# A change to a kernel

A Trainium2 kernel in Tile for eight cores. Each change is traced through the code before it is run; then its result is given, and at the end why.

## The inputs

From the reference program:

~~~python
D_MODEL = 2048
BATCH = 1
SEQ = 512
DEPTH = 1
CHUNK = 64
Q_BLOCK = 128
SB_HEADS = 8
SB_HEAD_DIM = 128
SB_WIDTH = SB_HEADS * SB_HEAD_DIM
SGU_GROUPS = 8
SGU_GROUP_DIM = 128
SGU_WIDTH = SGU_GROUPS * SGU_GROUP_DIM
SGU_LEN = 128
D_FF = 4 * D_MODEL
IN_COLS = 3 * SB_WIDTH + 2 * SGU_WIDTH + 2 * D_MODEL
EPS = 1e-6
kernel_name = "hybrid_stickbreak_sgu_block"
_drawn_inputs = setup_float32
def setup_float32(seed: int = 0) -> dict:
    key = jax.random.key(0)
    ks = jax.random.split(key, 16)
    f32 = jnp.float32
    nrm = lambda k, shape, s: jax.random.normal(k, shape, f32) * s
    return {
        "x": nrm(ks[0], (BATCH, SEQ, D_MODEL), 1.0),
        "g_mix": 1.0 + nrm(ks[1], (DEPTH, D_MODEL), 0.05),
        "w_in": nrm(ks[2], (DEPTH, D_MODEL, IN_COLS), D_MODEL ** -0.5),
        "g_q": 1.0 + nrm(ks[3], (DEPTH, SB_HEADS, SB_HEAD_DIM), 0.05),
        "g_k": 1.0 + nrm(ks[4], (DEPTH, SB_HEADS, SB_HEAD_DIM), 0.05),
        "sgu_ln_g": 1.0 + nrm(ks[5], (DEPTH, SGU_WIDTH), 0.05),
        "sgu_ln_b": nrm(ks[6], (DEPTH, SGU_WIDTH), 0.02),
        "w_spatial": nrm(ks[7], (DEPTH, SGU_GROUPS, SGU_LEN, SGU_LEN), SGU_LEN ** -0.5),
        "b_spatial": 1.0 + nrm(ks[8], (DEPTH, SGU_GROUPS, SGU_LEN), 0.05),
        "w_oa": nrm(ks[9], (DEPTH, SB_WIDTH, D_MODEL), SB_WIDTH ** -0.5),
        "w_ob": nrm(ks[10], (DEPTH, SGU_WIDTH, D_MODEL), SGU_WIDTH ** -0.5),
        "w_out": nrm(ks[11], (DEPTH, D_MODEL, D_MODEL), D_MODEL ** -0.5),
        "g_ff": 1.0 + nrm(ks[12], (DEPTH, D_MODEL), 0.05),
        "w_ff1": nrm(ks[13], (DEPTH, D_MODEL, D_FF), D_MODEL ** -0.5),
        "w_ff2": nrm(ks[14], (DEPTH, D_FF, D_MODEL), D_FF ** -0.5),
    }
def setup_float32(seed=0):
    import zlib
    import numpy as np
    out = dict(_drawn_inputs(seed))
    spreads = {}
    factors = {'g_q': 7.947, 'g_k': 7.617, 'sgu_ln_g': 3.799, 'sgu_ln_b': 8.0, 'b_spatial': 3.626}
    for name, (base, spread) in spreads.items():
        noise = np.random.default_rng([zlib.crc32(name.encode()), seed]).standard_normal(out[name].shape)
        drawn = base * np.exp(spread * noise) if base else spread * noise
        out[name] = __import__('jax').numpy.asarray(drawn.astype(out[name].dtype))
    for name, factor in factors.items():
        out[name] = (out[name] * factor).astype(out[name].dtype)
    return out
def setup_inputs():
    return {k: jnp.asarray(v).astype(jnp.bfloat16) for k, v in setup_float32(0).items()}
~~~

## The kernel

This version passes the check below.

~~~python
import concourse.bass as bass
from concourse import mybir
BF = mybir.dt.bfloat16
F32 = mybir.dt.float32
ALU = mybir.AluOpType
ACT = mybir.ActivationFunctionType
CORES = ("core_a", "core_b", "hbm")
GROUPS = [list(range(8))]
EPS = 1e-6
NEG = -30000.0
def input_shard_spec():
    return {
        "x": (None, None, CORES),
        "g_mix": (None, CORES),
        "g_q": (None, CORES, None),
        "g_k": (None, CORES, None),
        "sgu_ln_g": (None, CORES),
        "sgu_ln_b": (None, CORES),
        "w_spatial": (None, CORES, None, None),
        "b_spatial": (None, CORES, None),
        "w_oa": (None, None, CORES),
        "w_ob": (None, None, CORES),
        "w_out": (None, None, CORES),
        "g_ff": (None, CORES),
        "w_ff1": (None, None, CORES),
        "w_ff2": (None, None, CORES),
    }
def kernel(tc, ins, outs):
    nc = tc.nc
    PE, V, S, G, SP = nc.tensor, nc.vector, nc.scalar, nc.gpsimd, nc.sync
    out = outs[0]
    x = ins["x"]
    ET = mybir.EngineType
    DEP = mybir.DependencyInfo(mybir.DependencyClass.Sync, mybir.DependencyReason.DATA)
    with (
        tc.sbuf_pool(name="const", bufs=1) as cp,
        tc.sbuf_pool(name="acts", bufs=1) as ap_,
        tc.sbuf_pool(name="tmp", bufs=4) as tp,
        tc.psum_pool(name="mm", bufs=4) as mmp,
        tc.psum_pool(name="zz", bufs=2) as zzp,
        tc.psum_pool(name="sm", bufs=2) as smp,
        tc.manual_schedule(engines={ET.PE, ET.Activation, ET.DVE, ET.SP}),
    ):
        last = {}
        T = {}
        waiting = []
        def defer(n, fn):
            waiting.append([n, fn])
        def MM(*a, **k):
            last["pe"] = PE.matmul(*a, **k)
            for w in waiting:
                w[0] -= 1
            while waiting and waiting[0][0] <= 0:
                waiting.pop(0)[1]()
        def TR(*a):
            last["pe"] = PE.transpose(*a)
        def mm(dt=F32, shape=None):
            return mmp.tile(shape or [128, 512], dt, name="mm", tag="mm")
        def sm(shape, dt=F32):
            return smp.tile(shape, dt, name="sm", tag="sm")
        def A(i, shape, name):
            return ap_.tile(shape, BF, name=name, tag=f"A{i}")
        xo = ap_.tile([128, 4, 256], BF, name="xo")
        S.dma_start(out=xo[:], in_=x[0].rearrange("(t p) c -> p t c", p=128))
        pid = SP.partition_id()
        w_in = ins["w_in"]
        sp_loads = []
        def load_win(tile, c0, col, n):
            for kh in range(2):
                d = SP.dma_start(
                    out=tile[:, kh * 8:(kh + 1) * 8, c0:c0 + n],
                    in_=w_in[0, kh * 1024:(kh + 1) * 1024, bass.ds(pid * n + col, n)].rearrange("(k p) c -> p k c", p=128),
                )
                sp_loads.append(d)
        stag = cp.tile([128, 128], BF, name="stag")
        stag2 = cp.tile([128, 128], BF, name="stag2")
        zer = cp.tile([128, 512], BF, name="zer")
        V.memset(stag[:], 0.0)
        V.memset(zer[:], 0.0)
        S.dma_start(out=stag[0:2, :], in_=ins["g_mix"][0, :].rearrange("(k p) -> k p", p=128))
        S.preload_act_table_set("gelu_and_others")
        onesf = cp.tile([128, 128], F32, name="onesf")
        V.memset(onesf[:], 1.0)
        identf = cp.tile([128, 128], F32, name="identf")
        G.affine_select(out=identf[:], in_=onesf[:], compare_op=ALU.is_equal, fill=0.0, base=0, pattern=[[-1, 128]], channel_multiplier=1)
        ident = cp.tile([128, 128], BF, name="ident")
        V.tensor_copy(ident[:], identf[:])
        mhalf = cp.tile([128, 4], F32, name="mhalf")
        V.memset(mhalf[:], -0.5)
        V.memset(stag2[:], 0.0)
        w_ga = A(4, [128, 16, 256], "w_ga")
        w_vv = A(5, [128, 16, 256], "w_vv")
        w_qk = A(6, [128, 16, 256], "w_qk")
        w_gb = A(7, [128, 16, 256], "w_gb")
        w_u = ap_.tile([128, 16, 128], BF, name="w_u", tag="G0")
        load_win(w_ga, 0, 5120, 256)
        def load_rest(behind):
            first = len(sp_loads)
            load_win(w_qk, 0, 0, 128)
            load_win(w_qk, 128, 1024, 128)
            load_win(w_vv, 0, 2048, 128)
            load_win(w_vv, 128, 4096, 128)
            load_win(w_u, 0, 3072, 128)
            load_win(w_gb, 0, 7168, 256)
            tc.add_manual_dep(sp_loads[first].ins, behind.ins.name, DEP, reason="the x exchange goes first")
        wsp = cp.tile([128, 128], BF, name="wsp")
        rows = cp.tile([1, 1, 128], BF, name="rows")
        def load_small():
            G.dma_start(out=stag2[0:1, :], in_=ins["g_q"][0, :, :])
            G.dma_start(out=stag2[1:2, :], in_=ins["g_k"][0, :, :])
            G.dma_start(out=stag2[2:3, :], in_=ins["sgu_ln_g"][:, :])
            G.dma_start(out=stag2[3:5, :], in_=ins["g_ff"][0, :].rearrange("(k p) -> k p", p=128))
            G.dma_start(out=wsp[:], in_=ins["w_spatial"][0, 0, :, :])
            G.dma_start(out=stag2[5:6, :], in_=ins["sgu_ln_b"][:, :])
            G.dma_start(out=rows[:, 0, :], in_=ins["b_spatial"][0, :, :])
        w_ab = ap_.tile([128, 2, 8, 256], BF, name="w_ab", tag="w_ab")
        w_ob, w_oa = w_ab[:, 0], w_ab[:, 1]
        w1 = [ap_.tile([128, 16, 256], BF, name=f"w1_{i}") for i in range(4)]
        w2 = [ap_.tile([128, 8, 2, 256], BF, name="w2_0")]
        queue = []
        def later(dst, src):
            queue.append((dst, src))
        def halves(tile, src, n):
            r = src.rearrange("(k p) c -> p k c", p=128)
            for kh in range(2):
                later(tile[:, kh * n:(kh + 1) * n, :], r[:, kh * n:(kh + 1) * n, :])
        later(w_ob, ins["w_ob"][0].rearrange("(k p) c -> p k c", p=128))
        later(w_oa, ins["w_oa"][0].rearrange("(k p) c -> p k c", p=128))
        def later_wo():
            T["w_o"] = ap_.tile([128, 16, 256], BF, name="w_o", tag="w_o")
            halves(T["w_o"], ins["w_out"][0], 8)
        for i in range(4):
            halves(w1[i], ins["w_ff1"][0, :, i * 256:(i + 1) * 256], 8)
        def later_w2(i):
            for j in range(2):
                later(w2[i][:, :, j, :], ins["w_ff2"][0].rearrange("(r f j p) c -> p f j r c", r=8, f=4, j=2, p=128)[:, i, j])
        def pace(n=1):
            for _ in range(n):
                if queue:
                    dst, src = queue.pop(0)
                    d = SP.dma_start(out=dst, in_=src)
                    tc.add_manual_dep(d.ins, last["pe"].ins.name, DEP, reason="pace the weight loads")
        pc = cp.tile([128, 2], F32, name="pc")
        pc2 = cp.tile([128, 8], F32, name="pc2")
        gq = cp.tile([128, 1], F32, name="gq")
        trif = cp.tile([128, 128], F32, name="trif")
        tri = cp.tile([128, 128], BF, name="tri")
        mneg = cp.tile([128, 256], BF, name="mneg")
        nones = cp.tile([128, 128], BF, name="nones")
        epsc = cp.tile([128, 1], F32, name="epsc")
        nident = cp.tile([128, 128], BF, name="nident")
        onesm = cp.tile([128, 128], BF, name="onesm")
        gk, lng, gff, nlnb = pc2[:, 1:2], pc2[:, 2:3], pc2[:, 3:5], pc2[:, 6:7]
        G.affine_select(out=trif[:], in_=onesf[:], compare_op=ALU.is_ge, fill=0.0, base=0, pattern=[[-1, 128]], channel_multiplier=1)
        def warmup(warm, n):
            for _ in range(n):
                PE.matmul(warm[:], zer[:, 0:128], zer[:], start=True, stop=True)
        def first_consts():
            warm = zzp.tile([128, 512], F32, name="warm", tag="zz")
            warmup(warm, 4)
            ps = sm([128, 128], BF)
            TR(ps[:], stag[:], ident[:])
            V.tensor_copy(pc[:], ps[:, 0:2])
        def more_consts():
            V.tensor_scalar(tri[:], trif[:], -1.0, None, ALU.mult)
            V.memset(mneg[:, 128:256], 0.0)
            V.tensor_scalar(mneg[:, 0:128], trif[:], NEG, None, ALU.mult)
            V.memset(epsc[:], EPS)
            V.memset(onesm[:], 1.0 / 128.0)
        cur = {}
        def open_group(outs_, n):
            cur["cm"] = tc.collective(replica_groups=GROUPS, shared_outs=outs_, sems=n)
            cur["cc"] = cur["cm"].__enter__()
            cur["i"] = 0
        def close_group():
            cur["cm"].__exit__(None, None, None)
        def allgather(dst, src):
            cc, i = cur["cc"], cur["i"]
            cur["i"] += 1
            cc.remote_dma_broadcast_einops(dst, src, remote_sem=cc.sems[i], repeat="R p f -> S p R f")
            cc.wait_inc(cc.sems[i], 16, acquire=[dst])
        xT = [A(2 + h, [128, 2, 8, 2, 128], f"xT{h}") for h in range(2)]
        x_snd = ap_.tile([128, 4, 2, 128], BF, name="x_snd")
        ssq = cp.tile([128, 4], F32, name="ssq")
        ssq_all = cp.tile([128, 8, 4], F32, name="ssq_all")
        r = cp.tile([128, 4], F32, name="r")
        rT = cp.tile([128, 512], F32, name="rT")
        def xk(h, k):
            return xT[h][:, :, k // 2, k % 2, :]
        def prep(tb):
            pt = mm(BF, [128, 2, 128])
            for m in range(2):
                TR(pt[:, m, :], xo[:, tb, m * 128:(m + 1) * 128], ident[:])
            d = V.tensor_tensor(x_snd[:, tb], pt[:], pc[:].unsqueeze(2).to_broadcast([128, 2, 128]), ALU.mult)
            allgather(xT[tb // 2][:, tb % 2].rearrange("p r m t -> p r (m t)"), x_snd[:, tb].rearrange("p m t -> p (m t)"))
            jk = tp.tile([128, 256], BF, name="jk0", tag="jk", bufs=2)
            S.activation(jk[:], xo[:, tb, :], ACT.Square, accum_out=ssq[:, tb:tb + 1])
            return d
        def stat():
            V.tensor_reduce(r[:], ssq_all[:].rearrange("p r t -> p t r"), mybir.AxisListType.X, ALU.add)
            V.tensor_scalar(r[:], r[:], 1.0 / 2048.0, EPS, ALU.mult, ALU.add)
            G.tensor_tensor(r[:], r[:], mhalf[:], ALU.pow)
        rd = [cp.tile([128, 2, 2, 128], BF, name=f"rd{h}") for h in range(2)]
        def rdiag(h):
            for b in range(2):
                rc = r[:, 2 * h + b:2 * h + b + 1]
                S.mul(rd[h][:, 0, b], nident[:], rc)
                V.scalar_tensor_tensor(rd[h][:, 1, b], nident[:], rc, rd[h][:, 0, b], ALU.mult, ALU.subtract)
        def rbc(h):
            ps = sm([128, 256])
            for part in range(2):
                MM(ps[:], nones[:], rd[h][:, part].rearrange("p a b -> p (a b)"), start=(part == 0), stop=(part == 1))
            V.tensor_copy(rT[:, hs(h)], ps[:])
        def hs(h):
            return slice(h * 256, h * 256 + 256)
        def rTb(h):
            return rT[:, hs(h)].unsqueeze(1).to_broadcast([128, 2, 256])
        def proj(ps, w, h, m):
            for k in range(16):
                MM(ps, w[:, k, m * 128:(m + 1) * 128], xk(h, k), start=(k == 0), stop=(k == 15))
        tga = ap_.tile([128, 2, 2, 256], F32, name="tga")
        tgb = ap_.tile([128, 2, 2, 256], F32, name="tgb")
        def gate_evac(ps, tg, h):
            V.tensor_tensor(tg[:, h], ps[:], rTb(h), ALU.mult)
        def gate_tanh(tg, h):
            S.activation(tg[:, h], tg[:, h], ACT.Tanh, scale=0.5)
        v_sb = ap_.tile([128, 4, 128], BF, name="v_sb")
        vg = ap_.tile([128, 4, 128], F32, name="vg")
        st = cp.tile([128, 4, 2], F32, name="st")
        def vv(tb):
            ps = mm(F32, [128, 256])
            for k in range(16):
                MM(ps[:], xT[tb // 2][:, tb % 2, k // 2, k % 2, :], w_vv[:, k, :], start=(k == 0), stop=(k == 15))
            S.mul(vg[:, tb, :], ps[:, 128:256], r[:, tb:tb + 1])
            V.tensor_scalar(v_sb[:, tb, :], ps[:, 0:128], r[:, tb:tb + 1], None, ALU.mult)
        def vgelu():
            for tb in range(4):
                S.activation(vg[:, tb, :], vg[:, tb, :], ACT.Gelu, accum_out=st[:, tb, 0:1])
                jk = tp.tile([128, 128], F32, name="jk", tag="jk", bufs=2)
                V.scalar_tensor_tensor(jk[:], vg[:, tb, :], 1.0, vg[:, tb, :], ALU.mult, ALU.mult, accum_out=st[:, tb, 1:2])
        st_all = cp.tile([128, 8, 8], F32, name="st_all")
        st4 = cp.tile([128, 4, 8], F32, name="st4")
        mom = cp.tile([128, 4, 2], F32, name="mom")
        rstd = cp.tile([128, 4], F32, name="rstd")
        vn = ap_.tile([128, 4, 128], BF, name="vn")
        def ln_exchange():
            allgather(st_all[:], st[:].rearrange("p a b -> p (a b)"))
        def ln_stats():
            V.tensor_tensor(st4[:], st_all[:, 0:4, :], st_all[:, 4:8, :], ALU.add)
            V.tensor_tensor(st4[:, 0:2, :], st4[:, 0:2, :], st4[:, 2:4, :], ALU.add)
            V.tensor_tensor(mom[:].rearrange("p a b -> p (a b)"), st4[:, 0, :], st4[:, 1, :], ALU.add)
            V.tensor_scalar(mom[:], mom[:], 1.0 / 1024.0, None, ALU.mult)
            V.tensor_tensor(rstd[:], mom[:, :, 0], mom[:, :, 0], ALU.mult)
            V.tensor_tensor(rstd[:], mom[:, :, 1], rstd[:], ALU.subtract)
            V.tensor_scalar(rstd[:], rstd[:], 0.0, EPS, ALU.max, ALU.add)
            G.tensor_tensor(rstd[:], rstd[:], mhalf[:], ALU.pow)
        def ln_apply():
            for tb in range(4):
                V.tensor_scalar(vn[:, tb, :], vg[:, tb, :], mom[:, tb, 0:1], rstd[:, tb:tb + 1], ALU.subtract, ALU.mult)
        wT = cp.tile([128, 128], BF, name="wT")
        bias2 = cp.tile([128, 128], F32, name="bias2")
        def spatial_consts():
            ps = sm([128, 128], BF)
            TR(ps[:], stag2[:], ident[:])
            V.tensor_copy(pc2[:], ps[:, 0:8])
            V.tensor_scalar(gq[:], pc2[:, 0:1], 128.0 ** -0.5, None, ALU.mult)
            V.tensor_scalar(nlnb, pc2[:, 5:6], -1.0, None, ALU.mult)
        def spatial_consts1():
            ps = sm([128, 128], BF)
            TR(ps[:], wsp[:], ident[:])
            V.tensor_copy(wT[:], ps[:])
            V.memset(wT[64:128, 0:64], 0.0)
        nrow = cp.tile([128, 128], F32, name="nrow")
        def spatial_consts2():
            ps = sm([128, 2, 128])
            MM(ps[:, 0], nones[:], wT[:], start=True, stop=True)
            MM(ps[:, 1], nones[0:1, :], rows[:, 0, :], start=True, stop=True)
            V.tensor_scalar(nrow[:], ps[:, 1], -1.0, None, ALU.mult)
            V.scalar_tensor_tensor(bias2[:], ps[:, 0], nlnb, nrow[:], ALU.mult, ALU.add)
        qn = ap_.tile([128, 512], BF, name="qn")
        kn = ap_.tile([128, 512], BF, name="kn")
        qs = [None, None]
        sq = [None, None]
        def qk_evac(h, ps):
            qs[h] = tp.tile([128, 2, 256], F32, name="qs", tag="f2")
            V.tensor_tensor(qs[h][:], ps[:], rTb(h), ALU.mult)
            sq[h] = tp.tile([128, 512], BF, name="sq", tag="b1")
            S.activation(sq[h][:], qs[h][:].rearrange("p a b -> p (a b)"), ACT.Square)
        def qk_norm(h):
            ms = sm([128, 512])
            MM(ms[:], onesm[:], sq[h][:], start=True, stop=True)
            fac = tp.tile([128, 2, 256], F32, name="fac", tag="f2")
            facf = fac[:].rearrange("p a b -> p (a b)")
            S.activation(facf, ms[:], ACT.Ln, bias=epsc[:, 0:1])
            S.activation(facf, facf, ACT.Exp, scale=-0.5)
            V.scalar_tensor_tensor(qn[:, hs(h)], qs[h][:, 0, :], gq[:, 0:1], fac[:, 0, :], ALU.mult, ALU.mult)
            V.scalar_tensor_tensor(kn[:, hs(h)], qs[h][:, 1, :], gk, fac[:, 1, :], ALU.mult, ALU.mult)
        ug = ap_.tile([128, 512], F32, name="ug")
        def uproj(h):
            ps = mm(F32, [128, 256])
            proj(ps[:], w_u, h, 0)
            V.tensor_tensor(ug[:, hs(h)], ps[:], rT[:, hs(h)], ALU.mult)
        def ugelu():
            S.activation(ug[:], ug[:], ACT.Gelu)
        o_snd = ap_.tile([128, 2, 256], BF, name="o_snd")
        s_snd = ap_.tile([128, 512], BF, name="s_snd")
        def sgu():
            ps = sm([128, 4, 128])
            for b in range(4):
                MM(ps[:, b, :], vn[:, b, :], wT[:], start=True, stop=True)
            t1 = tp.tile([128, 4, 128], F32, name="t1", tag="f2")
            V.scalar_tensor_tensor(t1[:], ps[:], lng, bias2[:].unsqueeze(1).to_broadcast([128, 4, 128]), ALU.mult, ALU.add)
            for h in range(2):
                V.tensor_tensor(s_snd[:, hs(h)], t1[:, 2 * h:2 * h + 2].rearrange("p a b -> p (a b)"), ug[:, hs(h)], ALU.mult)
            for h in range(2):
                allgather(T["s_all"][:, h], s_snd[:, hs(h)])
        class Att:
            def __init__(self, h):
                self.h, self.nb = h, 2 * h + 2
                self.width = [512] * h + [384]
                self.hi, self.lo, self.at, self.z = [], [], [], []
                self.cols = []
                for sb in range(self.nb):
                    t0 = 128 if sb == self.nb - 1 else 0
                    self.cols.append((sb // 2, (sb % 2) * 256, 256 - t0, t0))
            def scores(self, p):
                h = self.h
                if h == 0:
                    zt = mm()
                else:
                    zt = zzp.tile([128, 512], F32, name="zz", tag="zz")
                self.z.append(zt)
                for sb in (2 * p, 2 * p + 1):
                    _, c0, n, t0 = self.cols[sb]
                    first = sb % 2 == 0
                    if sb >= 2 * h:
                        MM(zt[:, c0:c0 + n], ident[:], mneg[:, 0:n], start=first, stop=False, skip_group_check=True)
                        first = False
                    MM(zt[:, c0:c0 + n], kn[:, sb * 128:(sb + 1) * 128], qn[:, h * 256 + t0:h * 256 + 256], start=first, stop=True, skip_group_check=True)
            def soft(self):
                n = self.h + 1
                ms = []
                for p in range(n):
                    w, z = self.width[p], self.z[p]
                    m = tp.tile([128, 512], F32, name="att_m", tag="f2")
                    V.tensor_scalar(m[:, 0:w], z[:, 0:w], 30.0, None, ALU.min)
                    S.activation(m[:, 0:w], m[:, 0:w], ACT.Exp)
                    S.activation(m[:, 0:w], m[:, 0:w], ACT.Ln, bias=1.0)
                    ms.append(m)
                for p in range(n):
                    w, z, m = self.width[p], self.z[p], ms[p]
                    sp = tp.tile([128, 512], F32, name="att_sp", tag="f2")
                    V.tensor_tensor(sp[:, 0:w], m[:, 0:w], z[:, 0:w], ALU.max)
                    a = tp.tile([128, 512], BF, name="att_hi", tag="b1")
                    b = tp.tile([128, 512], BF, name="att_lo", tag="b1")
                    V.tensor_copy(a[:, 0:w], sp[:, 0:w])
                    V.tensor_tensor(b[:, 0:w], sp[:, 0:w], a[:, 0:w], ALU.subtract)
                    self.hi.append(a)
                    self.lo.append(b)
            def tails(self):
                nb, cols = self.nb, self.cols
                for sb in range(nb - 1, -1, -1):
                    p, c0, n, t0 = cols[sb]
                    zt = self.z[p]
                    MM(zt[:, c0:c0 + n], tri[:], self.hi[p][:, c0:c0 + n], start=False, stop=False, skip_group_check=True)
                    for s2 in range(sb + 1, nb):
                        p2, c2, n2, t2 = cols[s2]
                        d = t2 - t0
                        MM(zt[:, c0 + d:c0 + d + n2], nones[:], self.hi[p2][:, c2:c2 + n2], start=False, stop=False, skip_group_check=True)
                    MM(zt[:, c0:c0 + n], nident[:], self.lo[p][:, c0:c0 + n], start=False, stop=True, skip_group_check=True)
                    if sb % 2 == 0:
                        w = self.width[p]
                        a = tp.tile([128, 512], BF, name="att_a", tag="b1")
                        S.activation(a[:, 0:w], zt[:, 0:w], ACT.Exp)
                        self.at.insert(0, a)
            def values(self):
                h = self.h
                po = sm([128, 256])
                for sb, (p, c0, n, t0) in enumerate(self.cols):
                    MM(po[:, t0:256], v_sb[:, sb, :], self.at[p][:, c0:c0 + n], start=(sb == 0), stop=(sb == self.nb - 1))
                V.tensor_copy(o_snd[:, h, :], po[:])
                allgather(T["o_all"][:, h], o_snd[:, h, :])
        m_snd = ap_.tile([128, 2, 2, 256], BF, name="m_snd")
        m_all = [None, None]
        tas = [None, None]
        def merge_a(h):
            pa = mm(F32, [128, 2, 256])
            for m in range(2):
                for k in range(8):
                    MM(pa[:, m, :], w_oa[:, k, m * 128:(m + 1) * 128], T["o_all"][:, h, k, :], start=(k == 0), stop=(k == 7))
            tas[h] = tp.tile([128, 2, 256], F32, name="ma", tag="ta", bufs=2)
            V.scalar_tensor_tensor(tas[h][:], tga[:, h], 1.0, pa[:], ALU.add, ALU.mult)
        def merge_b(h):
            for m in range(2):
                pb = mm(F32, [128, 256])
                for k in range(8):
                    MM(pb[:], w_ob[:, k, m * 128:(m + 1) * 128], T["s_all"][:, h, k, :], start=(k == 0), stop=(k == 7))
                tb_ = tp.tile([128, 256], F32, name="mb", tag="f1", bufs=2)
                V.scalar_tensor_tensor(tb_[:], tgb[:, h, m, :], 1.0, pb[:], ALU.add, ALU.mult)
                V.tensor_tensor(m_snd[:, h, m, :], tb_[:], tas[h][:, m, :], ALU.add)
                allgather(m_all[h][:, m], m_snd[:, h, m, :])
        xn = ap_.tile([128, 4, 256], BF, name="xn")
        g_snd = ap_.tile([128, 4, 2, 128], BF, name="g_snd")
        g_all = [None, None]
        sx = cp.tile([128, 4], F32, name="sx")
        sx_all = cp.tile([128, 8, 4], F32, name="sx_all")
        rr2 = cp.tile([128, 4], F32, name="rr2")
        def wout(h):
            def send(b):
                tb = 2 * h + b
                pt = sm([128, 2, 128], BF)
                for m in range(2):
                    TR(pt[:, m, :], xn[:, tb, m * 128:(m + 1) * 128], ident[:])
                V.tensor_tensor(g_snd[:, tb], pt[:], gff.unsqueeze(2).to_broadcast([128, 2, 128]), ALU.mult)
                allgather(g_all[h][:, b], g_snd[:, tb].rearrange("p a b -> p (a b)"))
                if tb == 3:
                    allgather(sx_all[:], sx[:])
                    close_group()
            for b in range(2):
                tb = 2 * h + b
                ps = mm(F32, [128, 256])
                n = 0
                for m in range(2):
                    for rk in range(8):
                        MM(ps[:], m_all[h][:, m, rk, b * 128:(b + 1) * 128], T["w_o"][:, rk * 2 + m, :], start=(n == 0), stop=(n == 15))
                        n += 1
                V.scalar_tensor_tensor(xn[:, tb, :], ps[:], 0.5, xo[:, tb, :], ALU.mult, ALU.add)
                jk = tp.tile([128, 256], BF, name="jk2", tag="jk", bufs=2)
                S.activation(jk[:], xn[:, tb, :], ACT.Square, accum_out=sx[:, tb:tb + 1])
                defer(8, lambda b=b: send(b))
        def ff_scale():
            V.tensor_reduce(rr2[:], sx_all[:].rearrange("p r t -> p t r"), mybir.AxisListType.X, ALU.add)
            V.tensor_scalar(rr2[:], rr2[:], 1.0 / 2048.0, EPS, ALU.mult, ALU.add)
            V.reciprocal(rr2[:], rr2[:])
        act_tag = [[2, 3, 4, 5], [6, 7, 0, 1]]
        act_all = [None, None]
        def ff1(h):
            for fp in range(4):
                ps = mm(F32, [128, 2, 2, 128])
                for j in range(2):
                    for k in range(16):
                        MM(ps[:, j], w1[fp][:, k, j * 128:(j + 1) * 128],
                           g_all[h][:, :, k // 2, (k % 2) * 128:(k % 2) * 128 + 128], start=(k == 0), stop=(k == 15))
                if h == 0 and fp == 0:
                    for hh in range(2):
                        act_all[hh] = [A(act_tag[hh][f], [128, 8, 512], f"act{hh}{f}") for f in range(4)]
                    open_group([a[:] for hh in range(2) for a in act_all[hh]], 8)
                a = tp.tile([128, 512], BF, name="ft", tag="ft", bufs=3)
                pf = ps[:].rearrange("p a b c -> p (a b c)")
                rl = tp.tile([128, 512], F32, name="rl", tag="f2")
                S.activation(rl[:], pf, ACT.Relu)
                V.tensor_tensor(a[:], rl[:], pf, ALU.mult)
                allgather(act_all[h][fp][:], a[:])
                yield fp
        y_snd = ap_.tile([128, 4, 256], BF, name="y_snd")
        def ff2(tb):
            h, b = tb // 2, tb % 2
            if tb == 0:
                for hh in range(2):
                    full[hh] = ap_.tile([128, 2, 2048], BF, name=f"full{hh}", tag=("G0", "o_all")[hh])
                open_group([f[:] for f in full], 8)
            f = full[h][:, b, :].rearrange("p (r c) -> p r c", r=8)
            o = out[0, tb * 128:(tb + 1) * 128, :].rearrange("p (r c) -> p r c", r=8)
            for c0, c1 in (((0, 256),) if tb < 3 else ((0, 64), (64, 128), (128, 192), (192, 224), (224, 256))):
                ps = mm(F32, [128, c1 - c0])
                n = 0
                for fp in range(4):
                    for rk in range(8):
                        for j in range(2):
                            MM(ps[:], act_all[h][fp][:, rk, j * 256 + b * 128:j * 256 + b * 128 + 128], w2[fp][:, rk, j, c0:c1], start=(n == 0), stop=(n == 63))
                            n += 1
                V.scalar_tensor_tensor(y_snd[:, tb, c0:c1], ps[:], rr2[:, tb:tb + 1], xn[:, tb, c0:c1], ALU.mult, ALU.add)
                for p0, p1 in ((0, 128),):
                    allgather(f[p0:p1, :, c0:c1], y_snd[p0:p1, tb, c0:c1])
                    SP.dma_start(out=o[p0:p1, :, c0:c1], in_=f[p0:p1, :, c0:c1])
        full = [None, None]
        T["o_all"] = ap_.tile([128, 2, 8, 256], BF, name="o_all", tag="o_all")
        T["s_all"] = ap_.tile([128, 2, 8, 256], BF, name="s_all", tag="s_all")
        open_group([xT[0][:], xT[1][:], ssq_all[:]], 5)
        first_consts()
        for tb in range(4):
            d = prep(tb)
        allgather(ssq_all[:], ssq[:])
        close_group()
        load_rest(d)
        load_small()
        warmup(zzp.tile([128, 512], F32, name="warm2", tag="zz"), 5)
        V.memset(nones[:], -1.0)
        V.tensor_scalar(nident[:], identf[:], -1.0, None, ALU.mult)
        more_consts()
        stat()
        rdiag(0)
        rdiag(1)
        pg = [mm(F32, [128, 2, 256]) for _ in range(2)]
        for tb in range(4):
            h, b = tb // 2, tb % 2
            for m in range(2):
                for k in range(16):
                    MM(pg[h][:, m, b * 128:(b + 1) * 128], w_ga[:, k, m * 128:(m + 1) * 128], xT[h][:, b, k // 2, k % 2, :], start=(k == 0), stop=(k == 15))
        def evac(h):
            rbc(h)
            gate_evac(pg[h], tga, h)
            gate_tanh(tga, h)
        ps = mm(F32, [128, 2, 256])
        ps2 = mm(F32, [128, 2, 256])
        defer(4, lambda: evac(0))
        defer(12, lambda: evac(1))
        proj(ps[:, 0, :], w_qk, 0, 0)
        proj(ps2[:, 0, :], w_qk, 1, 0)
        S.preload_act_table_set("natural_log_exp_and_others")
        for h in range(2):
            m_all[h] = A(h, [128, 2, 8, 256], f"m_all{h}")
        open_group([T["o_all"][:], T["s_all"][:], st_all[:], m_all[0][:], m_all[1][:]], 9)
        defer(4, spatial_consts)
        defer(10, spatial_consts1)
        proj(ps[:, 1, :], w_qk, 0, 1)
        qk_evac(0, ps)
        defer(12, lambda: qk_norm(0))
        spatial_consts2()
        later_wo()
        proj(ps2[:, 1, :], w_qk, 1, 1)
        pace(2)
        qk_evac(1, ps2)
        att = [Att(0), Att(1)]
        att[0].scores(0)
        att[0].soft()
        defer(12, lambda: qk_norm(1))
        vv(0)
        pace(2)
        vv(1)
        pace(2)
        att[0].tails()
        att[1].scores(0)
        att[1].scores(1)
        att[1].soft()
        vv(2)
        pace(2)
        att[0].values()
        vv(3)
        pace(2)
        defer(8, att[1].tails)
        uproj(0)
        S.preload_act_table_set("gelu_and_others")
        vgelu()
        ln_exchange()
        uproj(1)
        ugelu()
        att[1].values()
        ps = mm(F32, [128, 2, 256])
        proj(ps[:, 0, :], w_gb, 0, 0)
        ln_stats()
        proj(ps[:, 1, :], w_gb, 0, 1)
        pace(2)
        gate_evac(ps, tgb, 0)
        gate_tanh(tgb, 0)
        ln_apply()
        ps = mm(F32, [128, 2, 256])
        defer(10, sgu)
        proj(ps[:, 0, :], w_gb, 1, 0)
        proj(ps[:, 1, :], w_gb, 1, 1)
        gate_evac(ps, tgb, 1)
        gate_tanh(tgb, 1)
        merge_a(0)
        merge_b(0)
        merge_a(1)
        for h in range(2):
            g_all[h] = ap_.tile([128, 2, 8, 256], BF, name=f"g_all{h}", tag=("G0", "o_all")[h])
        merge_b(1)
        close_group()
        open_group([g_all[0][:], g_all[1][:], sx_all[:]], 5)
        wout(0)
        wout(1)
        w2.append(ap_.tile([128, 8, 2, 256], BF, name="w2_1", tag="w_ab"))
        w2.append(ap_.tile([128, 8, 2, 256], BF, name="w2_2", tag="s_all"))
        w2.append(ap_.tile([128, 8, 2, 256], BF, name="w2_3", tag="w_o"))
        for i in range(4):
            later_w2(i)
        for h in range(2):
            for fp in ff1(h):
                if h == 0:
                    pace(2)
        close_group()
        assert not queue, len(queue)
        ff_scale()
        for tb in range(4):
            ff2(tb)
        close_group()
~~~

## The check

Each version is built for the chip and then run in the instruction-level simulator with its race detector on. The run must end, and the outputs must be finite and agree with the reference within bounds. A version can fail by a data race, a semaphore race, a deadlock, NaN or inf, wrong values, a read of memory that it has not written, or a refusal by the build. The simulator fills memory that was never written with NaN and refuses most reads of bytes that still belong to an earlier tile. Tile gives a tile its slot at its first write; tiles of one tag take their slots in the order in which the code first writes them, while other ready work may be reordered; a deadlock over slots is found when the kernel is built.

## Change 1, to the kernel above

~~~diff
--- before.py
+++ after.py
@@ -156,8 +156,6 @@
             for _ in range(n):
                 PE.matmul(warm[:], zer[:, 0:128], zer[:], start=True, stop=True)
         def first_consts():
-            warm = zzp.tile([128, 512], F32, name="warm", tag="zz")
-            warmup(warm, 4)
             ps = sm([128, 128], BF)
             TR(ps[:], stag[:], ident[:])
             V.tensor_copy(pc[:], ps[:, 0:2])
@@ -179,20 +177,25 @@
             cur["i"] += 1
             cc.remote_dma_broadcast_einops(dst, src, remote_sem=cc.sems[i], repeat="R p f -> S p R f")
             cc.wait_inc(cc.sems[i], 16, acquire=[dst])
-        xT = [A(2 + h, [128, 2, 8, 2, 128], f"xT{h}") for h in range(2)]
+        xT = [A(2, [128, 2, 8, 2, 128], "xT0"), A(3, [128, 8, 2, 2, 128], "xT1")]
         x_snd = ap_.tile([128, 4, 2, 128], BF, name="x_snd")
         ssq = cp.tile([128, 4], F32, name="ssq")
         ssq_all = cp.tile([128, 8, 4], F32, name="ssq_all")
         r = cp.tile([128, 4], F32, name="r")
         rT = cp.tile([128, 512], F32, name="rT")
         def xk(h, k):
-            return xT[h][:, :, k // 2, k % 2, :]
+            return xT[0][:, :, k // 2, k % 2, :] if h == 0 else xT[1][:, k // 2, :, k % 2, :]
+        def xkt(tb, k):
+            return xT[0][:, tb, k // 2, k % 2, :] if tb < 2 else xT[1][:, k // 2, tb - 2, k % 2, :]
         def prep(tb):
             pt = mm(BF, [128, 2, 128])
             for m in range(2):
                 TR(pt[:, m, :], xo[:, tb, m * 128:(m + 1) * 128], ident[:])
             d = V.tensor_tensor(x_snd[:, tb], pt[:], pc[:].unsqueeze(2).to_broadcast([128, 2, 128]), ALU.mult)
-            allgather(xT[tb // 2][:, tb % 2].rearrange("p r m t -> p r (m t)"), x_snd[:, tb].rearrange("p m t -> p (m t)"))
+            if tb < 2:
+                allgather(xT[0][:, tb].rearrange("p r m t -> p r (m t)"), x_snd[:, tb].rearrange("p m t -> p (m t)"))
+            elif tb == 3:
+                allgather(xT[1][:].rearrange("p r b m t -> p r (b m t)"), x_snd[:, 2:4].rearrange("p b m t -> p (b m t)"))
             jk = tp.tile([128, 256], BF, name="jk0", tag="jk", bufs=2)
             S.activation(jk[:], xo[:, tb, :], ACT.Square, accum_out=ssq[:, tb:tb + 1])
             return d
@@ -230,7 +233,7 @@
         def vv(tb):
             ps = mm(F32, [128, 256])
             for k in range(16):
-                MM(ps[:], xT[tb // 2][:, tb % 2, k // 2, k % 2, :], w_vv[:, k, :], start=(k == 0), stop=(k == 15))
+                MM(ps[:], xkt(tb, k), w_vv[:, k, :], start=(k == 0), stop=(k == 15))
             S.mul(vg[:, tb, :], ps[:, 128:256], r[:, tb:tb + 1])
             V.tensor_scalar(v_sb[:, tb, :], ps[:, 0:128], r[:, tb:tb + 1], None, ALU.mult)
         def vgelu():
@@ -476,7 +479,7 @@
         full = [None, None]
         T["o_all"] = ap_.tile([128, 2, 8, 256], BF, name="o_all", tag="o_all")
         T["s_all"] = ap_.tile([128, 2, 8, 256], BF, name="s_all", tag="s_all")
-        open_group([xT[0][:], xT[1][:], ssq_all[:]], 5)
+        open_group([xT[0][:], xT[1][:], ssq_all[:]], 4)
         first_consts()
         for tb in range(4):
             d = prep(tb)
@@ -484,7 +487,7 @@
         close_group()
         load_rest(d)
         load_small()
-        warmup(zzp.tile([128, 512], F32, name="warm2", tag="zz"), 5)
+        warmup(zzp.tile([128, 512], F32, name="warm", tag="zz"), 7)
         V.memset(nones[:], -1.0)
         V.tensor_scalar(nident[:], identf[:], -1.0, None, ALU.mult)
         more_consts()
@@ -496,7 +499,7 @@
             h, b = tb // 2, tb % 2
             for m in range(2):
                 for k in range(16):
-                    MM(pg[h][:, m, b * 128:(b + 1) * 128], w_ga[:, k, m * 128:(m + 1) * 128], xT[h][:, b, k // 2, k % 2, :], start=(k == 0), stop=(k == 15))
+                    MM(pg[h][:, m, b * 128:(b + 1) * 128], w_ga[:, k, m * 128:(m + 1) * 128], xkt(tb, k), start=(k == 0), stop=(k == 15))
         def evac(h):
             rbc(h)
             gate_evac(pg[h], tga, h)
@@ -522,20 +525,20 @@
         pace(2)
         qk_evac(1, ps2)
         att = [Att(0), Att(1)]
-        att[0].scores(0)
-        att[0].soft()
         defer(12, lambda: qk_norm(1))
         vv(0)
         pace(2)
+        att[0].scores(0)
+        att[0].soft()
         vv(1)
         pace(2)
-        att[0].tails()
         att[1].scores(0)
         att[1].scores(1)
         att[1].soft()
         vv(2)
         pace(2)
-        att[0].values()
+        att[0].tails()
+        defer(8, att[0].values)
         vv(3)
         pace(2)
         defer(8, att[1].tails)
~~~

### Trace

1. The hunks, in order.
- `first_consts`: drops tile `warm` (PSUM tag `zz`) and four warmup matmuls.
- `xT`: `xT1` becomes `[128, 8, 2, 2, 128]` (tag A3); `xk` and a new `xkt` index it; `prep` gathers blocks 2 and 3 together at tb == 3.
- `vv`: reads through `xkt`.
- `open_group`: sems 5 to 4.
- Second warmup: 5 to 7 matmuls, tile renamed, tag `zz`.
- The w_ga loop: reads through `xkt`.
- Attention: `att[0].scores/soft` move behind `vv(0)`; `att[0].tails` moves from before `att[1].scores` to after `vv(2)`; `att[0].values` is deferred by 8 matmuls into `vv(3)`. Tags touched: `mm`, `zz`, `sm`, `f2`, `b1`.

2. Warmups. Does anything wait on the removed `warm`? It was written and never read. `zer` is still set by `V.memset(zer[:], 0.0)` before its remaining use. The `zz` tag now sees one warm tile, then the two tiles of `att[1].scores`; with two slots the second score tile needs the warm slot, released when seven matmuls end, long before. Closed.

3. Layout of `xT1`. Elements per partition: 8·2·2·128 = 4096, 8 KiB, the same as 2·8·2·128. Destination `p r (b m t)` is [128, 8, 512]; source `x_snd[:, 2:4]` as `p (b m t)` is [128, 512]. Rank r's block b, half m lands at `xT1[:, r, b, m, :]`. Reader `xkt(3, 5)` takes `xT[1][:, 2, 1, 1, :]`: rank 2, block 1, half 1, global columns 2·256 + 128 on, which is k = 5. `xkt(0, k)` is the old index. `xk(1, k)` gives `xT[1][:, k // 2, :, k % 2, :]`, [128, 2, 128], 256 moving columns in (b, t) order. The partition stays dim 0 and the inner run is 128 contiguous elements, so the operand is legal.

4. The combined send reads `x_snd` blocks 2 and 3. Block 2 is written by `d` in prep(2), block 3 in prep(3) just above the gather. Both precede it in code, and Tile orders the read after both writes. Semaphores: indices 0 (tb 0), 1 (tb 1), 2 (tb 3), 3 (ssq); four used, four opened, each waited for 16 once. `load_rest(d)` still gets prep(3)'s instruction. Closed.

5. Does the moved `att[0].scores` see ready operands? `qk_norm(0)` is deferred 12 behind `qk_evac(0)`; two matmuls from `spatial_consts2` and ten of `proj(ps2[:, 1, :], ...)` fire it. `qk_norm(1)` now fires at matmul 12 of `vv(0)`, ahead of `att[0].scores`. So qn and kn of both halves are written before either score. Closed.

6. PSUM tag `mm`, four slots, first writes: pt0–pt3, pg0, pg1, ps, ps2, vv0, z of att 0, vv1, vv2, vv3. At vv2 the live holders are at most z, and vv0 and vv1, whose evacuations stand before `att[1].soft` on ACT and DVE; ps2 was read by `qk_evac(1)`. vv2 gets a slot without help from anything later. Closed.

7. Tag `f2`, four slots: qs0, fac0, qs1, fac1, m0, sp0, then m1a, m1b, sp1a, sp1b. m0 takes qs0's slot, sp0 fac0's, m1a qs1's, m1b fac1's (all read by the qn/kn writes above), sp1a m0's, sp1b sp0's after `V.tensor_tensor(b[:, 0:w], sp[:, 0:w], a[:, 0:w], ALU.subtract)`. Every release comes earlier in code. Closed.

8. Tag `b1` comes from `tc.sbuf_pool(name="tmp", bufs=4)` without an override: four slots. Its users are `sq`, `att_hi`, `att_lo`, `att_a`. First-write order in the code before the change: sq0, sq1, hi0, lo0, att_a of att 0 (in `tails`), hi1a, lo1a, hi1b, lo1b. The fifth, att_a, took sq0's slot; hi1a sq1's; lo1a and hi1b the slots of hi0 and lo0, which `att[0].tails` had finished; lo1b waited for att_a, released by `att[0].values`, which PE reached after `vv(2)` without needing lo1b. That made progress.

9. After the change the order is sq0 (s0), sq1 (s1), hi0 (s2), lo0 (s3), hi1a, lo1a, hi1b, lo1b, att_a. hi1a takes s0, lo1a takes s1, both free once the two `onesm` matmuls have read sq0 and sq1. hi1b must wait for hi0. Its last reader is in `att[0].tails`, now behind `vv(2)`. Does DVE stuck at hi1b stop PE from getting there? PE needs only `vv(2)`'s slot (step 6) and hi0, lo0, already written. PE runs the five tail matmuls: sb = 1 reads hi0 and lo0, sb = 0 reads hi0, hi0 through `nones`, and lo0. Then s2 and s3 are released, and hi1b and lo1b take them. No stop here.

10. Next is `a = tp.tile([128, 512], BF, name="att_a", tag="b1")` with `S.activation(a[:, 0:w], zt[:, 0:w], ACT.Exp)` in `att[0].tails`. Which slot is free? s0 to s3 hold hi1a, lo1a, hi1b, lo1b. All four are read only in `att[1].tails`: hi in the `tri` and `nones` matmuls, lo in the `nident` matmul. So this Exp on ACT waits for PE to execute `att[1].tails`.

11. Where is PE by then? `defer(8, att[0].values)` fires after matmul 8 of `vv(3)`. Its matmul reads `self.at[p]`, the att_a tile. `defer(8, att[1].tails)` is registered after `vv(3)` and fires in `uproj(0)`. PE is in `manual_schedule`, so it keeps code order: values, rest of `vv(3)`, eight matmuls of `uproj(0)`, then `att[1].tails`. PE waits at values for the Exp; the Exp waits for a `b1` slot; the slot waits for `att[1].tails` behind values on PE. That is a cycle.

12. Could att_a instead get hi0's or lo0's slot ahead of hi1b or lo1b? That would break the cycle. Tiles of one tag are first written in code order, and `att[1].soft()` writes hi1b and lo1b before `att[0].tails()` writes att_a; so they take s2 and s3 first. The cycle stands whatever the timing.

13. Remaining place: `sm`, two slots. `att[0].values` takes one for `po` inside `vv(3)`; earlier `sm` tiles (qk_norm's `ms`) are read by then. Nothing further.

14. Weighing. The x exchange with its new layout and semaphore count holds. The attention reorder leaves att 0's probabilities tile needing a fifth `b1` slot while all four belong to att 1, and the instructions freeing them stand behind the reader of that tile on PE. It is certain on every schedule and met when the slots are assigned, so the build should report a deadlock before any value is computed.

Verdict before the run: it deadlocks (chance of passing: 4 in 100).

### Result

The version deadlocked.

~~~text
concourse.bass_interp.DeadlockException: Deadlock detected!
Tile att_a_642 (needed by I-643, InstActivation from kernel.py::377) is waiting for a slot of tag 'b1' of pool 'tmp' (bufs=4); all of that tag's slots are held by att_hi_606, att_hi_612, att_lo_607, att_lo_613.
If the tiles on a line above must be live at the same time, raise bufs= for their tag or give some of them another tag.
Core 0, ins I-654, InstMatmult from kernel.py::50 deadlocked waiting for instruction I-643, InstActivation from kernel.py::377 to complete in instruction I-654
Core 0, ins I-655, InstMatmult from kernel.py::50 deadlocked waiting for instruction I-643, InstActivation from kernel.py::377 to complete in instruction I-655
Core 0, ins I-655, InstMatmult from kernel.py::50 deadlocked waiting for instruction I-654, InstMatmult from kernel.py::50 to start in instruction I-655
Core 0, ins I-656, InstTensorCopy from kernel.py::384 deadlocked waiting for instruction I-654, InstMatmult from kernel.py::50 to complete in instruction I-656
Core 0, ins I-656, InstTensorCopy from kernel.py::384 deadlocked waiting for instruction I-655, InstMatmult from kernel.py::50 to complete in instruction I-656
Core 0, ins I-657, InstRemoteDMABroadcastHostgenTriggerAnt from kernel.py::178 deadlocked waiting for instruction I-656, InstTensorCopy from kernel.py::384 to complete in instruction I-657
Core 0, ins I-658, InstRemoteWaitInc from kernel.py::179 deadlocked waiting for instruction I-657, InstRemoteDMABroadcastHostgenTriggerAnt from kernel.py::178 to complete in instruction I-658
Core 0, ins I-659, InstMatmult from kernel.py::50 deadlocked waiting for instruction I-655, InstMatmult from kernel.py::50 to start in instruction I-659
Core 0, ins I-661, InstMatmult from kernel.py::50 deadlocked waiting f
~~~

## Trying a fix

Steps 9 to 12 found this: `att_a_642`, written by the Exp I-643, is the fifth `b1` tile; `att_hi_606`, `att_lo_607`, `att_hi_612` and `att_lo_613` hold the four slots until `att[1].tails`, behind the values matmuls I-654 and I-655 on PE. The printed message is cut at its end.

~~~diff
--- before.py
+++ after.py
@@ -535,8 +535,8 @@
         att[1].scores(0)
         att[1].scores(1)
-        att[1].soft()
         vv(2)
         pace(2)
         att[0].tails()
+        att[1].soft()
         defer(8, att[0].values)
         vv(3)
~~~

`att_a` of half 0 is now first written before half 1's four tiles, so it takes a slot left by `sq`. The last `att_lo` waits for `att[0].values`, which needs nothing from it: `vv(3)` has its `mm` slot from evacuations placed before `att[1].soft`. The first Exp of `att[1].tails` gets the second pair's `att_lo` slot. No space is added. What remains is a fault in the new x exchange that the build stop hid. Chance of passing: 90 in 100.

The patched version passed the check.

The run confirms that writing `att_a` before `att[1].soft()` cures the cycle. It tests no hunk alone, and the patched version was not run on a chip. The patch gives up the place of `att[1].soft()` ahead of `vv(2)`. In the failing version `att_a` is not "the fifth `b1` tile" but the ninth first written. The fault in the x exchange that the forecast feared did not show.

## Why change 1 failed

The rule is Tile's stated one: tiles of one tag are first written in code order, so a tile cannot overtake those written ahead of it for a slot. If those tiles hold all the tag's slots and every release stands on an in-order engine behind the reader of the waiting tile, that tile never gets a slot. In the passing kernel `att[0].tails()` stood before `att[1].soft()`, so `att_a` was fifth and had sq0's slot.

On a chip. The build stops while the instructions are being ordered, so no program exists and nothing reaches a chip.

The trace in hindsight. Steps 10 and 11 decided it, and step 12 closed the one way out.

Step 6 holds: the last four `mm` tiles before vv2 are ps2, vv0, z and vv1, and vv2 can take the slot of ps2, which `qk_evac(1)` has read. Step 10 is inexact in "All four are read only in `att[1].tails`": the subtraction in `att[1].soft` that writes each lo tile also reads the hi tile. The last reader of all four is still in `att[1].tails`, so the finding is unchanged.

The deadlock did not test the layout of `xT1` and its four semaphores. The patched version keeps both and passed, which agrees with steps 3 and 4.

To carry over. When a change moves one stage's first writes ahead of another's within a shared tag, list that tag's first writes in the new code order. Check for each tile that, once the tiles ahead of it have their slots, at least one slot can be released without waiting, through data or through the code order of an engine, for that tile.
